# A change to a kernel

A Trainium2 kernel in Tile. Each change is traced through the code before it is run; then its result is given, and at the end why.

## The inputs

From the reference program:

~~~python
D_MODEL = 1024
BATCH = 1
SEQ = 1024
DEPTH = 1
SSM_WIDTH = D_MODEL // 2
SSM_GROUP = 16
SSM_GROUPS = SSM_WIDTH // SSM_GROUP
SSM_STATE = 64
DT_MIN = 0.001
DT_MAX = 0.1
HEAD_DIM = 64
HEADS_PER_GROUP = 4
ATTN_PATTERNS = ((128, 1), (512, 4), (2048, 16))
N_HEADS = HEADS_PER_GROUP * len(ATTN_PATTERNS)
ATTN_WIDTH = N_HEADS * HEAD_DIM
ATTN_OUT_WIDTH = HEADS_PER_GROUP * HEAD_DIM
ROPE_THETA = 10000.0
N_BRANCHES = 2
IN_WIDTH = SSM_WIDTH + 3 * ATTN_WIDTH + N_BRANCHES * D_MODEL
D_FF = -(-8 * D_MODEL // (3 * 256)) * 256
CONV_WIDTH = 3
LN_EPS = 1e-5
NEG_INF = -1e30
DEEPNORM_ALPHA = (2 * DEPTH) ** 0.25
DEEPNORM_BETA = (8 * DEPTH) ** -0.25
kernel_name = "hybrid_s5_dilated_attn_convffn_deepnorm"
~~~

The reference program's inputs, by name, type and shape:

~~~text
x: float32 [1, 1024, 1024]
positions: int32 [1, 1024]
w_in: float32 [1, 1024, 4864]
b_in: float32 [1, 4864]
ssm_lam_re: float32 [1, 2, 32, 64]
ssm_lam_im: float32 [1, 2, 32, 64]
ssm_log_dt: float32 [1, 2, 32]
ssm_b_re: float32 [1, 2, 32, 64, 16]
ssm_b_im: float32 [1, 2, 32, 64, 16]
ssm_c_re: float32 [1, 2, 32, 16, 64]
ssm_c_im: float32 [1, 2, 32, 16, 64]
ssm_d: float32 [1, 512]
w_glu_v: float32 [1, 512, 1024]
w_glu_g: float32 [1, 512, 1024]
w_attn_br: float32 [1, 256, 1024]
w_out: float32 [1, 1024, 1024]
ln1_g: float32 [1, 1024]
ln1_b: float32 [1, 1024]
w_up: float32 [1, 1024, 5632]
conv_w: float32 [1, 3, 5632]
conv_b: float32 [1, 5632]
w_down: float32 [1, 2816, 1024]
ln2_g: float32 [1, 1024]
ln2_b: float32 [1, 1024]
~~~

## The kernel

This version passes the check below. Parts that the changes do not touch are left out, as marked.

~~~python
import math
from contextlib import ExitStack
import numpy as np
import concourse.bass as bass
from concourse import mybir
F32 = mybir.dt.float32
F32R = mybir.dt.float32r
I32 = mybir.dt.int32
AF = mybir.ActivationFunctionType
ALU = mybir.AluOpType
PSUM = bass.MemoryType.PSUM
DRAM = bass.MemoryType.DRAM
P = 128
S = 1024
D = 1024
KT = 8
NG = 32
NST = 64
NCH = 16
SSMW = 512
HD = 64
NFF = 22
ALPHA = 2.0 ** 0.25
EPS = 1e-5
RMAGIC = 12582912.0
NEG = -1e30
TCK = {"schedule_with_timeline_sim": True}
DILS = (1, 4, 16)
LAG = 3
GATES0 = 8
KEEP = 5
def _parts(value, bits, n):
    out, rest = [], value
    for _ in range(n - 1):
        e = math.floor(math.log2(abs(rest))) - bits + 1
        p = math.floor(rest / 2.0 ** e) * 2.0 ** e
        out.append(p)
        rest -= p
    out.append(float(np.float32(rest)))
    return out
PI_PARTS = _parts(math.pi, 8, 4)
TWO_PI_PARTS = [2.0 * p for p in PI_PARTS]
INV_PI = float(np.float32(1.0 / math.pi))
INV_2PI = float(np.float32(0.5 / math.pi))
TWO_PI_DN = float(np.nextafter(np.float32(2.0 * math.pi), np.float32(0)))
if TWO_PI_DN * 0.5 > math.pi:
    TWO_PI_DN = float(np.nextafter(np.float32(TWO_PI_DN), np.float32(0)))
PI_DN = float(np.nextafter(np.float32(math.pi), np.float32(0)))
_OUTS = [((S, D), "float32")]
# ... lines 50 to 67 left out
def prepare(inp):
# ... lines 69 to 77 left out
    def ftiles(m):
        n = m.shape[1] // P
        return c(m.reshape(-1, P, n, P).transpose(2, 1, 0, 3).reshape(n, P, -1))
    o["wq"] = ftiles(w[:, 512:1280])
    o["wk"] = ftiles(w[:, 1280:2048])
# ... lines 83 to 89 left out
    o["lam"] = c(np.tile(np.concatenate(lam, axis=1), (2, 1)))
# ... lines 91 to 107 left out
class K:
    def __init__(self, tc, A, out, dbg=None):
        self.tc, self.nc, self.A, self.out, self.dbg = tc, tc.nc, A, out, dbg or {}
        self.pinned = False
    def pool(self, name, bufs, space=bass.MemoryType.SB, side=None):
        return self.tc.tile_pool(name=name, bufs=bufs, space=space, side=side, reuse_waits="tile")
    def tt(self, out, a, b, op, eng=None):
        (eng or self.nc.vector).tensor_tensor(out, a, b, op)
    def ts(self, out, a, s1, op0, s2=None, op1=None, eng=None):
        e = eng or self.nc.vector
        if op1 is None:
            e.tensor_scalar(out, a, s1, None, op0)
        else:
            e.tensor_scalar(out, a, s1, s2, op0, op1)
    def stt(self, out, a, s, b, op0, op1):
        self.nc.vector.scalar_tensor_tensor(out, a, s, b, op0, op1)
    def act(self, out, a, f, **kw):
        self.nc.scalar.activation(out, a, f, **kw)
    def split(self, raw, hi, lo, lo_eng):
        self.act(hi, raw, AF.Copy)
        lo_eng.tensor_tensor(lo, raw, hi.bitcast(F32), ALU.subtract)
    def load_w(self, src, eng=None, keep=None):
        nc, r = self.nc, self.ring
        raw = r.tile([P, 1024], F32, tag="raw", name="raw")
        nc.sync.dma_start(raw, src)
        if keep:
            self.n_kept = getattr(self, "n_kept", 0) + 1
        hi, lo = ((keep.tile([P, 1024], F32R, name=f"w{t}{self.n_kept}") if keep else r.tile([P, 1024], F32R, tag=t, name=f"w{t}"))
                  for t in ("hi", "lo"))
        self.split(raw, hi, lo, eng or nc.gpsimd)
        return hi, lo
    def mm(self, *args, **kw):
        self.pin(self.nc.tensor.matmul(*args, **kw))
    def transpose(self, out, a):
        self.pin(self.nc.tensor.transpose(out, a, self.ident))
    def pin(self, ins):
        if self.pinned:
            self.tc.keep_in_program_order(ins)
    def mm3_steps(self, ps, terms):
        n = len(terms)
        for i, (ah, al, bh, bl) in enumerate(terms):
            self.mm(ps, ah, bh, start=(i == 0), stop=False)
            yield
            self.mm(ps, ah, bl, start=False, stop=False)
            yield
            self.mm(ps, al, bh, start=False, stop=(i == n - 1))
            yield
    def mm3(self, ps, terms):
        for _ in self.mm3_steps(ps, terms):
            pass
    def rint(self, out, a):
        self.ts(out, a, RMAGIC, ALU.add, RMAGIC, ALU.subtract)
    def run(self, upto="all"):
        tc, nc, A = self.tc, self.nc, self.A
        with ExitStack() as ctx:
            cst = ctx.enter_context(self.pool("cst", 1))
            self.ring = ctx.enter_context(self.pool("ring", 3))
            dram = ctx.enter_context(tc.tile_pool(name="dram", bufs=1, space=DRAM))
            self.gd = [dram.tile([P, S], F32, name=f"gd{i}") for i in range(16)]
            self.qkd = [dram.tile([192, S], F32, name=f"qkd{i}") for i in range(12)]
            self.csd = [dram.tile([P, 256], F32, name=f"csd{i}") for i in range(3)]
            self.vd = [dram.tile([S, 256], F32, name=f"vd{i}") for i in range(3)]
            self.zd = [dram.tile([P, 1024], F32, name=f"zd{i}") for i in range(4)]
            self.hd = [dram.tile([P, D], F32, name=f"hd{i}") for i in range(8)]
            self.kd = [dram.tile([P, 240], F32, name=f"kd{i}") for i in range(8)]
            self.atd = [dram.tile([S, 264], F32, name=f"atd{i}") for i in range(2)]
            cbig = cst.tile([P, 320 + 3 * P], F32, name="cbig")
            self.csm = csm = cst.tile([P, 8], F32, name="csm")
# ... lines 176 to 183 left out
            with ExitStack() as cx:
# ... lines 185 to 188 left out
                for k in range(KT):
                    self.xh.append(xp.tile([P, S], F32R, name=f"xh{k}"))
                    self.xl.append(xp.tile([P, S], F32R, name=f"xl{k}"))
# ... lines 192 to 195 left out
                        self.feature_tile(A["wk"][2 * gi + pr], self.bq[:, 6 + 2 * gi + pr:7 + 2 * gi + pr], self.qkd[6 + 2 * gi + pr])
# ... lines 197 to 202 left out
                def gates():
                    for i in range(GATES0, 16):
                        yield from self.feature_steps(A["wg"][i], self.bg[:, i:i + 1], self.gd[i], i == 15)
                self.attention_phase(atp, gates(), (16 - GATES0) * 48)
            mp = right.enter_context(self.pool("mp", 1, side="right"))
            self.mh = mp.tile([P, KT, S], F32R, name="mh")
            self.ml = mp.tile([P, KT, S], F32R, name="ml")
# ... lines 210 to 212 left out
    def feature_tile(self, *args):
        for _ in self.feature_steps(*args):
            pass
    def feature_steps(self, src, bias, dst, last=False):
        nc = self.nc
        wh, wl = self.load_w(src)
        wh, wl = (t.rearrange("p (k f) -> p k f", k=KT) for t in (wh, wl))
        cols = [slice(512 * h, 512 * h + 512) for h in range(2)]
        pss = [self.psg.tile([P, 512], F32, tag="a", name="psg") for _ in range(2)]
        steps = [self.mm3_steps(pss[h], [(wh[:, k], wl[:, k], self.xh[k][:, cols[h]], self.xl[k][:, cols[h]]) for k in range(KT)])
                 for h in range(2)]
        if last:
            for _ in range(KT):
                for st in steps:
                    for _ in range(3):
                        next(st)
                        yield
        for h in range(2):
            c, ps = cols[h], pss[h]
            yield from steps[h]
            o = self.gsb.tile([P, 512], F32, tag="g", name="gout")
# ... lines 234 to 241 left out
    def v_tiles(self, gi):
        nc = self.nc
        wv = [self.load_w(self.A["wv"][gi, q]) for q in range(2)]
        wv = [[t.rearrange("p (k f) -> p k f", k=4) for t in w] for w in wv]
        for i in range(0, 8, 2):
            o = self.gsb.tile([P, 2, 256], F32, tag="g", name="vout")
            ps = self.psg.tile([P, 2, 256], F32, tag="a", name="psv")
            for e in range(2):
                c = slice(P * (i + e), P * (i + e) + P)
                self.mm3(ps[:, e], [(self.xh[k][:, c], self.xl[k][:, c], wv[k // 4][0][:, k % 4], wv[k // 4][1][:, k % 4])
                                    for k in range(KT)])
            self.tt(o, ps, self.bv[:, 256 * gi:256 * gi + 256].unsqueeze(1).to_broadcast([P, 2, 256]), ALU.add)
            nc.sync.dma_start(self.vd[gi][P * i:P * i + 2 * P, :].rearrange("(e p) f -> p e f", e=2), o)
    def ssm_phase(self, cs, bp):
        tc, nc, A = self.tc, self.nc, self.A
        co = cs.enter_context(self.pool("co", 1))
        self.utm = co.tile([P, NG, 8, NCH], F32, name="utm")
        wts = {}
        with self.pool("xraw", 1) as xr:
            raws = []
            for q in range(2):
                rw = xr.tile([P, 1024], F32, name=f"rawu{q}")
                raws.append(rw)
                for a in range(4):
                    kt = 4 * q + a
                    c = slice(256 * a, 256 * a + 256)
                    nc.sync.dma_start(rw[:, c], A["wu"][0, q][:, c])
                    rx = xr.tile([P, S], F32, name=f"rawx{kt}")
                    raws.append(rx)
                    if kt == 0:
                        for h in range(2):
                            cc = slice(512 * h, 512 * h + 512)
                            nc.sync.dma_start(rx[:, cc], A["xT"][kt][:, cc])
                    else:
                        nc.sync.dma_start(rx, A["xT"][kt])
            bud = co.tile([P, 2, SSMW], F32, name="bud")
            lam = co.tile([P, 2, 64], F32, name="lam")
            ldt = co.tile([P, 64], F32, name="ldt")
# ... lines 280 to 282 left out
            for q in range(2):
                hi = self.ring.tile([P, 1024], F32R, tag="hi", name="uhi")
                lo = self.ring.tile([P, 1024], F32R, tag="lo", name="ulo")
                wts[0, q] = hi, lo
                for a in range(4):
                    kt = 4 * q + a
                    c = slice(256 * a, 256 * a + 256)
                    nc.vector.tensor_copy(hi[:, c], raws[5 * q][:, c])
                    self.tt(lo[:, c], raws[5 * q][:, c], hi[:, c].bitcast(F32), ALU.subtract)
                    for h in range(2 if kt == 0 else 1):
                        cc = slice(512 * h, 512 * h + 512) if kt == 0 else slice(0, S)
                        self.split(raws[5 * q + 1 + a][:, cc], self.xh[kt][:, cc], self.xl[kt][:, cc], nc.vector)
        nc.sync.dma_start(self.cbig, A["cbig"])
# ... lines 296 to 298 left out
        bqg = bp.tile([P, 28], F32, name="bqg")
        self.bq, self.bg = bqg[:, 0:12], bqg[:, 12:28]
        self.bv = bp.tile([P, 768], F32, name="bvt")
# ... lines 302 to 304 left out
        with self.pool("psu", 4, space=PSUM) as psu:
            def evac(s2, half, ps):
                c = slice(256 * half, 256 * half + 256)
                for j in range(2):
                    self.tt(self.utm[:, 16 * half:16 * half + 16, 2 * s2 + j], ps[:, j].rearrange("p (g c) -> p g c", c=NCH),
                            bub[:, c].rearrange("p (g c) -> p g c", c=NCH), ALU.add)
            def lhs(t, kt, s):
                return t[kt][:, 7 - s::8]
            ps = [psu.tile([P, 2, 256], F32, tag="u", name=f"psu{i}") for i in range(4)]
            for kt in range(8):
                wh, wl = (t.rearrange("p (a n) -> p a n", a=4)[:, kt % 4] for t in wts[0, kt // 4])
                for s in range(8):
                    o = ps[s // 2][:, s % 2]
                    a, b = lhs(self.xh, kt, s), lhs(self.xl, kt, s)
                    st = kt == 0 and s % 2 == 0
                    nc.tensor.matmul(o, a, wh, start=st, stop=False, skip_group_check=True)
                    nc.tensor.matmul(o, a, wl, start=False, stop=False, skip_group_check=True)
# ... lines 322 to 324 left out
            for q in range(2):
                wts[1, q] = self.load_w(A["wu"][1, q])
            for s2 in range(4):
                pt = psu.tile([P, 2, 256], F32, tag="u", name="psu_b")
                for j in range(2):
                    terms = []
                    for kt in range(8):
                        wh, wl = (t.rearrange("p (a n) -> p a n", a=4)[:, kt % 4] for t in wts[1, kt // 4])
                        s = 2 * s2 + j
                        terms.append((lhs(self.xh, kt, s), lhs(self.xl, kt, s), wh, wl))
# ... lines 335 to 341 left out
        for cb in range(4):
            z = self.late.tile([P, 8, P], F32, tag="z", name="z", bufs=1)
# ... lines 344 to 347 left out
            for h in range(2):
                zt = self.late.tile([P, 4, P], F32, tag="zt", name="zt", bufs=1)
                pt = pst.tile([P, 4, P], F32, tag="t", name="psz")
# ... lines 351 to 354 left out
    def coefficients(self, co, lre, lim, ldt):
        ts, tt, stt = self.ts, self.tt, self.stt
        nc = self.nc
        n_ = [0]
        def t(shape=(P, 64), dt=F32):
            n_[0] += 1
            return self.tmp.tile(list(shape), dt, tag=f"c{n_[0]}", name=f"c{n_[0]}")
        self.tmpx = self.pool("ctmp", 1, side="right")
        self.tmp = self.tmpx.__enter__()
        def exp_parts(x0, lo, hi, need_e, need_m1):
# ... lines 365 to 367 left out
            self.rint(n, n)
            stt(r, n, -0.693359375, x, ALU.mult, ALU.add)
            stt(r, n, 2.12194440e-4, r, ALU.mult, ALU.add)
            ts(p, r, 1.0 / 362880.0, ALU.mult)
            for k in (40320.0, 5040.0, 720.0, 120.0, 24.0, 6.0):
                stt(p, p, 1.0 / k, r, ALU.add, ALU.mult)
            stt(p, p, 0.5, r, ALU.add, ALU.mult)
            tt(em, p, r, ALU.mult)
            tt(em, em, r, ALU.add)
# ... lines 377 to 381 left out
            for src, dst in ((n1, s1), (n, s2)):
                ts(dst, src, 127.0, ALU.add, 8388608.0, ALU.mult)
                nc.vector.tensor_copy(ii, dst)
                nc.vector.tensor_copy(dst, ii.bitcast(F32))
            e = m1 = None
            if need_e:
                e = t()
                stt(e, em, 1.0, s1, ALU.add, ALU.mult)
                tt(e, e, s2, ALU.mult)
            if need_m1:
# ... lines 392 to 406 left out
        self.rho = co.tile([P, 64], F32, name="rho")
        nc.vector.tensor_copy(self.rho, e8)
        n, r, r2, e, d = t(), t(), t(), t(), t()
        ts(n, y, INV_PI, ALU.mult)
        self.rint(n, n)
        stt(r, n, -PI_PARTS[0], y, ALU.mult, ALU.add)
        stt(r, n, -PI_PARTS[1], r, ALU.mult, ALU.add)
        rl = t()
        nc.vector.memset(rl, 0.0)
# ... lines 416 to 430 left out
        for k in (13, 11, 9, 7, 5, 3):
            sg = 1.0 if (k // 2) % 2 == 0 else -1.0
            stt(sn, sn, sg / f(k), r2, ALU.add, ALU.mult)
        stt(sn, sn, 1.0, r, ALU.add, ALU.mult)
        ts(cn, r2, 1.0 / f(16), ALU.mult)
        for k in (14, 12, 10, 8, 6, 4, 2):
            sg = 1.0 if (k // 2) % 2 == 0 else -1.0
            stt(cn, cn, sg / f(k), r2, ALU.add, ALU.mult)
        ts(cn, cn, 1.0, ALU.add)
        s2, cx, am1, ar, ai = t(), t(), t(), t(), t()
        stt(s2, sn, 2.0, sn, ALU.mult, ALU.mult)
        ts(cx, s2, -1.0, ALU.mult, 1.0, ALU.add)
        tt(am1, em1, cx, ALU.mult)
        tt(am1, am1, s2, ALU.subtract)
        ts(ar, am1, 1.0, ALU.add)
        stt(ai, sn, 2.0, cn, ALU.mult, ALU.mult)
        tt(ai, ai, ex, ALU.mult)
        den, kr, ki, q = t(), t(), t(), t()
# ... lines 449 to 460 left out
        self.fh = fh = co.tile([P, 64], F32, name="fh")
        self.fl = fl = co.tile([P, 64], F32, name="fl")
        ts(fh, r, INV_PI, ALU.mult)
        ts(fh, fh, 192.0, ALU.add, 192.0, ALU.subtract)
        for part in PI_PARTS:
            stt(r, fh, -part, r, ALU.mult, ALU.add)
        tt(r, r, rl, ALU.add)
        ts(fl, r, INV_PI, ALU.mult)
        for z in (fh, fl):
            ts(z[:, 32:64], z[:, 32:64], -1.0, ALU.mult)
        self.pk = [co.tile([P, 8, 64], F32, name=f"pk{i}") for i in range(2)]
        self.pq = [co.tile([P, 9, 64], F32, name=f"pq{i}") for i in range(2)]
        up, dn = slice(0, 64), slice(64, 128)
        a0, b0 = self.pk[0][:, 0], self.pk[1][:, 0]
        nc.vector.tensor_copy(a0[up], kr[up])
# ... lines 476 to 490 left out
        self.rotary_tables(t)
        self.tmpx.__exit__(None, None, None)
    def rotary_tables(self, t):
        nc, ts = self.nc, self.ts
# ... lines 495 to 502 left out
        for part in TWO_PI_PARTS:
            self.stt(an, nn, -part, an, ALU.mult, ALU.add)
        ts(an, an, PI_DN, ALU.min, -PI_DN, ALU.max)
        for i, z in ((1, -1.0), (2, 1.0)):
# ... lines 507 to 513 left out
    def ssm_u8(self, b, blk, pst, dsk):
        nc = self.nc
        pt = pst.tile([P, 4, P], F32, tag="t", name="psu8")
        for g in range(4):
            nc.tensor.transpose(pt[:, g], self.utm[:, 4 * b + g].rearrange("p s c -> p (s c)"), self.ident)
        u8 = self.late.tile([P, 4, P], F32, tag="u8", name="u8")
        self.act(u8, pt, AF.Copy)
        du = self.late.tile([P, 4, 8, NCH], F32, tag="du", name="du")
        dv = dsk[:, 64 * b:64 * b + 64].rearrange("p (g c) -> p g c", g=4).unsqueeze(2).to_broadcast([P, 4, 8, NCH])
        nc.gpsimd.tensor_tensor(du, self.utm[:, 4 * b:4 * b + 4], dv, ALU.mult)
        return u8, du
    def ssm_block(self, b, blk, pst, pss, psy, u8, du, zv):
        nc, tt, ts = self.nc, self.tt, self.ts
        gp = nc.gpsimd
        up, dn = slice(0, 64), slice(64, 128)
        sgn = self.csm[:, 2:3]
        bc = blk.tile([P, 4, 2, 4, NCH], F32, tag="bc", name="bc")
        for h in range(2):
            nc.scalar.dma_start(bc[64 * h:64 * h + 64].rearrange("p a d g c -> p (a d g c)"), self.A["bc"][b])
        X, CA, XB = {}, {}, {}
        for d in range(2):
            c0 = 32 * d + 4 * b
            cols = slice(c0, c0 + 4)
            def outer(pw, vec, m, rev):
                v = pw[:, ::-1] if rev else pw
                v = v[:, 0:m, cols].rearrange("p l g -> p g l").unsqueeze(3)
                w = bc[:, vec, d].unsqueeze(2)
                return v.to_broadcast([P, 4, m, NCH]), w.to_broadcast([P, 4, m, NCH])
            for which, m, pw, v1, v2 in ((0, 8, self.pk, 0, 1), (1, 9, self.pq, 2, 3)):
                o = (self.late if which else blk).tile([P, 4, m, NCH], F32, tag=f"X{which}{d}", name=f"X{which}{d}", bufs=1 + which)
                q = blk.tile([P, 4, 9, NCH], F32, tag="Xq", name="Xq", bufs=1)[:, :, 0:m]
# ... lines 545 to 554 left out
            xb = blk.tile([P, 4, 2, NCH], F32, tag=f"XB{d}", name=f"XB{d}", bufs=1)
# ... lines 556 to 558 left out
        pk = pst.tile([P, 4, P], F32, tag="t", name="psk")
# ... lines 560 to 564 left out
        kp = blk.tile([P, 240], F32, tag="kp", name="kp", bufs=1)
# ... lines 566 to 569 left out
        M = self.late.tile([P, 4, P], F32, tag="M", name="M")
# ... lines 571 to 574 left out
        for d in range(2):
            pt = pst.tile([P, 4, P], F32, tag="t", name="pst")
            for g in range(4):
                nc.tensor.transpose(pt[:, g], X[d][:, g].rearrange("p a c -> p (a c)"), self.ident)
            win[d] = blk.tile([P, 4, P], F32, tag=f"win{d}", name=f"win{d}", bufs=1)
            self.act(win[d], pt, AF.Copy)
        st = {}
        for d in range(2):
            c0 = 32 * d + 4 * b
            k8 = self.k8.unsqueeze(1).to_broadcast([P, 4, P])
            fh = self.fh[:, c0:c0 + 4].unsqueeze(2).to_broadcast([P, 4, P])
            fl = self.fl[:, c0:c0 + 4].unsqueeze(2).to_broadcast([P, 4, P])
            th = blk.tile([P, 4, P], F32, tag="th", name="th", bufs=1)
            t2 = blk.tile([P, 4, P], F32, tag="t2", name="t2", bufs=1)
            SS = blk.tile([P, 4, P], F32, tag="SS", name="SS")
# ... lines 590 to 597 left out
            CC = blk.tile([P, 4, P], F32, tag="CC", name="CC")
# ... lines 599 to 601 left out
            ps = pss.tile([P, 4, P], F32, tag="s", name="pss")
            for g in range(4):
                nc.tensor.matmul(ps[:, g], win[d][:, g], u8[:, g], start=True, stop=True)
            w1 = blk.tile([P, 4, P], F32, tag="w1", name="w1")
            w2 = blk.tile([P, 4, P], F32, tag="w2", name="w2")
# ... lines 607 to 611 left out
            for g in range(4):
                rho = self.rho[:, c0 + g:c0 + g + 1].to_broadcast([P, P])
                v = slice(None, None, -1) if d else slice(None)
                nc.vector.tensor_tensor_scan(w[:, g, v], rho, w1[:, g, v], 0.0, ALU.mult, ALU.add)
            tt(w2[up], w[dn], SS[dn], ALU.mult)
            tt(w2[dn], w[up], SS[up], ALU.mult)
            (nc.vector if b == 7 else gp).tensor_tensor(w1, w1, CC, ALU.mult)
            sr = self.late.tile([P, 4, P + 2], F32, tag=f"sr{d}", name=f"sr{d}", bufs=1)
# ... lines 620 to 623 left out
        py = psy.tile([P, 4, P], F32, tag="y", name="psy")
# ... lines 625 to 632 left out
    def attention_phase(self, atp, filler, n_filler):
        tc, nc, A, tt = self.tc, self.nc, self.A, self.tt
        gp = nc.gpsimd
        self.at = atp.tile([P, 2, S], F32, name="at")
        with ExitStack() as cx:
            ac = cx.enter_context(self.pool("ac", 1))
            rp = cx.enter_context(self.pool("rp", 6))
            qp = cx.enter_context(self.pool("qp", 2))
            wk = cx.enter_context(self.pool("awk", 2))
            w3 = cx.enter_context(self.pool("aw3", 3))
            pss = cx.enter_context(self.pool("psS", 2, space=PSUM))
            psp = cx.enter_context(self.pool("psP", 2, space=PSUM))
            pso = cx.enter_context(self.pool("psO", 2, space=PSUM))
            COS = ac.tile([P, S], F32, name="cos")
            SIN = ac.tile([P, S], F32, name="sin")
# ... lines 648 to 651 left out
            def prepare_group(gi):
# ... lines 653 to 655 left out
                for which, off in (("k", 6), ("q", 0)):
                    ro = qp.tile([P, 2, S], F32, tag=which, name=which)
                    for pr in range(2):
                        src = self.qkd[off + 2 * gi + pr]
                        src = src.rearrange("(h r) t -> h r t", h=2)
                        for z in range(2):
                            c = slice(512 * z, 512 * z + 512)
                            qb = rp.tile([P, 512], F32, tag="qb", name="qb")
                            nc.sync.dma_start(qb, src[:, 0:64, c])
                            qs = rp.tile([P, 512], F32, tag="qb", name="qs")
# ... lines 666 to 672 left out
                vt = qp.tile([P, 9, 256], F32, tag="v", name="v")
# ... lines 674 to 688 left out
            for t in range(n_units + 5):
                if t < n_units:
                    gi, i, u = 2 - t // 16, t % 16 // 2, t % 2
                    if t % 16 == 6 and gi > 0:
                        with tc.issue_after(self.rope_load):
                            groups[gi - 1] = prepare_group(gi - 1)
                    if u == 0:
                        st = w3.tile([P, 264], F32, tag="st", name="st")
                        po = pso.tile([P, 4, HD], F32, tag="o", name="pso")
                    parts[t] = self.attend(gi, i, u, groups[gi], st, po, wk, w3, pss, psp)
                for b in (t, t - 1, t - 2, t - 4):
                    if b in parts and next(parts[b], "end") == "end":
                        del parts[b]
                while done < (t + 1) * n_filler // (n_units + 4) and next(filler, "end") != "end":
                    done += 1
            for _ in filler:
                pass
            self.pinned = False
    def attend(self, gi, i, u, group, st, po, wk, w3, pss, psp):
# ... lines 708 to 730 left out
        n = hi - lo
        r = slice(64 * u, 64 * u + 64)
        ps = pss.tile([P, 2, 256], F32, tag="S", name="psS")
        for e in range(2):
            self.mm(ps[:, e, 0:n], q[r, e, q0:q0 + P], k[r, e, lo:hi], start=True, stop=True,
                             skip_group_check=True)
        sm = wk.tile([P, 2, 256], F32, tag="sm", name="sm", bufs=3)
        nm = w3.tile([P, 2], F32, tag="nm", name="nm")
# ... lines 739 to 748 left out
        pp = psp.tile([P, 2, 2, P], F32, tag="p", name="psp")
        pt = w3.tile([P, 2, 2, P], F32, tag="pt", name="pt")
        for e in range(2):
            for ci, (c0, cn, _) in enumerate(chunks):
                self.transpose(pp[0:cn, ci, e], sm[:, e, c0:c0 + cn])
        ranges = ([(slice(0, len(chunks)), chunks[0][1])] if len({cn for _, cn, _ in chunks}) == 1 else
                  [(slice(ci, ci + 1), cn) for ci, (_, cn, _) in enumerate(chunks)])
        for cs, cn in ranges:
            if u == 0:
# ... lines 758 to 761 left out
        for e in range(2):
            h = u + 2 * e
            for ci, (c0, cn, vi) in enumerate(chunks):
                self.mm(po[:, h], pt[0:cn, ci, e], vt[0:cn, vi, HD * h:HD * h + HD],
                                 start=(ci == 0), stop=(ci == len(chunks) - 1), skip_group_check=True)
        if u == 0:
            return
        if d != 1:
            self.act(st[:, 0:256], po.rearrange("p h e -> p (h e)"), AF.Copy)
            dst = self.atd[gi - 1]
            if d == 4:
# ... lines 773 to 777 left out
        else:
            acc = self.combine(i, st, po, wk, w3)
            yield
            self.attention_out(i, acc, psp)
    def combine(self, i, st, po, wk, w3):
        nc, tt = self.nc, self.tt
        scale = HD ** -0.5
        og = wk.tile([P, 2, 264], F32, tag="og", name="og", bufs=1)
        for g in range(2):
            nc.sync.dma_start(og[:, g], self.atd[g][P * i:P * i + P, :])
        mx = w3.tile([P, 4], F32, tag="mx", name="mx")
        tt(mx, st[:, 256:260], og[:, 0, 256:260], ALU.max)
        tt(mx, mx, og[:, 1, 256:260], ALU.max)
        e = w3.tile([P, 3, 4], F32, tag="e", name="e")
        dn = w3.tile([P, 3, 4], F32, tag="dn", name="dn")
# ... lines 793 to 803 left out
        acc = wk.tile([P, 4, HD], F32, tag="acc", name="acc", bufs=1)
        t2 = wk.tile([P, 4, HD], F32, tag="acc2", name="acc2", bufs=1)
        def w(g):
            return e[:, g].unsqueeze(2).to_broadcast([P, 4, HD])
        tt(acc, po, w(0), ALU.mult)
        for g in (1, 2):
            tt(t2, src[g][:, 0:256].rearrange("p (h e) -> p h e", h=4), w(g), ALU.mult)
            tt(acc, acc, t2, ALU.add)
        return acc
    def attention_out(self, i, acc, psp):
        ps = psp.tile([P, 512], F32, tag="p", name="psat")
        for j in range(2):
            self.transpose(ps[:, P * j:P * j + P], acc[:, 2 * j:2 * j + 2].rearrange("p h e -> p (h e)"))
        c = slice(P * i, P * i + P)
        v = ps[:, 0:256].rearrange("p (j t) -> p j t", j=2)
        self.act(self.at[:, :, c], v, AF.Copy)
    def layer_norm(self, r, g, b, wk, done, cols=(slice(0, 512), slice(512, 1024))):
        nc = self.nc
        st = wk.tile([P, 4, 6], F32, tag="bst", name="bst")
        n = len(cols)
        for h, c in enumerate(cols):
            nc.vector.bn_stats(st[:, h], r[:, c])
        mv = wk.tile([P, 2], F32, tag="mv", name="mv")
        nc.vector.bn_aggr(mv, st[:, 0:n])
        sd = wk.tile([P, 1], F32, tag="sd", name="sd")
        self.act(sd, mv[:, 1:2], AF.Sqrt, bias=self.csm[:, 5:6])
        nc.vector.reciprocal(sd, sd)
        for h in range(2):
            c = slice(512 * h, 512 * h + 512)
            self.stt(r[:, c], r[:, c], mv[:, 0:1], g[:, c], ALU.subtract, ALU.mult)
            self.stt(r[:, c], r[:, c], sd, b[:, c], ALU.mult, ALU.add)
            done(h, c)
    def mix_phase(self):
        nc, A, tt = self.nc, self.A, self.tt
        with ExitStack() as cx:
# ... lines 839 to 841 left out
            zp = cx.enter_context(self.pool("zp", 2))
            wk = cx.enter_context(self.pool("gwk", 2))
            pa = cx.enter_context(self.pool("pa", 3, space=PSUM, side="right"))
            zh, zl = [], []
            for cb in range(4):
                zh.append(zt.tile([P, S], F32R, name=f"zh{cb}"))
                zl.append(zt.tile([P, S], F32R, name=f"zl{cb}"))
            ath = zt.tile([P, 2, S], F32R, name="ath")
            atl = zt.tile([P, 2, S], F32R, name="atl")
            first = self.load_w(A["wglu"][0])
            zi = []
            for cb in range(4):
                zi.append((zp if cb % 2 == 0 else self.ring).tile([P, S], F32, tag="zi" if cb % 2 == 0 else "raw", name="zi"))
                nc.sync.dma_start(zi[cb], self.zd[cb])
            for h in range(2):
                for cb in range(4):
# ... lines 858 to 861 left out
                    else:
                        self.act(a, v, AF.Copy)
                    tt(b, v, a.bitcast(F32), ALU.subtract, nc.gpsimd if cb % 2 else None)
            sp, ab = {}, {}
            def glu(j):
                wh, wl = first if j == 0 else self.load_w(A["wglu"][j])
                wh, wl = (t.rearrange("p (k f) -> p k f", k=8) for t in (wh, wl))
                for h in range(2):
                    c = slice(512 * h, 512 * h + 512)
                    sg = wk.tile([P, 512], F32, tag="sg", name="sg", bufs=3)
                    nc.sync.dma_start(sg, self.gd[j][:, c])
                    self.act(sg, sg, AF.Sigmoid)
                    ps = {}
                    for m in (1, 0):
                        ps[m] = self.psg.tile([P, 512], F32, tag="a", name=f"psv{m}")
                        self.mm3(ps[m], [(wh[:, 4 * m + k], wl[:, 4 * m + k], zh[k][:, c], zl[k][:, c]) for k in range(4)])
                    gg = wk.tile([P, 512], F32, tag="gg", name="gg")
                    self.act(gg, ps[1], AF.Sigmoid)
                    tt(gg, ps[0], gg, ALU.mult)
                    sp[j, h] = spp.tile([P, 512], F32, tag="sp", name="sp")
                    nc.gpsimd.tensor_tensor(sp[j, h], gg, sg, ALU.mult)
            def mix(j):
                if j % 4 == 0:
                    raw = self.ring.tile([P, 1024], F32, tag="raw", name="abr")
                    nc.sync.dma_start(raw, A["wab"][j // 4])
                    ah = abp.tile([P, 4, 2, P], F32R, name="abh")
                    al = abp.tile([P, 4, 2, P], F32R, name="abl")
                    self.split(raw, ah.rearrange("p a b f -> p (a b f)"), al.rearrange("p a b f -> p (a b f)"), nc.gpsimd)
                    ab[0] = ah, al
                if j == 0:
                    for h in range(2):
                        c = slice(512 * h, 512 * h + 512)
                        self.split(self.at[:, :, c], ath[:, :, c], atl[:, :, c], nc.vector)
                ah, al = ab[0]
                for h in range(2):
                    c = slice(512 * h, 512 * h + 512)
                    ga = wk.tile([P, 512], F32, tag="ga", name="ga", bufs=3)
                    nc.sync.dma_start(ga, self.gd[8 + j][:, c])
                    self.act(ga, ga, AF.Sigmoid)
                    pb = pa.tile([P, 512], F32, tag="a", name="psab")
                    self.mm3(pb, [(ah[:, j % 4, k], al[:, j % 4, k], ath[:, k, c], atl[:, k, c]) for k in range(2)])
                    tt(ga, pb, ga, ALU.mult)
                    nc.gpsimd.tensor_tensor(ga, ga, sp[j, h], ALU.add)
                    self.split(ga, self.mh[:, j, c], self.ml[:, j, c], nc.vector)
            for j in range(KT + LAG):
                if j < KT:
                    glu(j)
                if j >= LAG:
                    mix(j - LAG)
    def ffn(self, right):
        tc, nc, A, tt = self.tc, self.nc, self.A, self.tt
        mh, ml = self.mh, self.ml
        with ExitStack() as ch:
            chh = ExitStack()
            hp = chh.enter_context(self.pool("hp", 1))
            hh = hp.tile([P, KT, S], F32R, name="hh")
            hl = hp.tile([P, KT, S], F32R, name="hl")
            with ExitStack() as cx:
                wk = cx.enter_context(self.pool("owk", 4))
                lw = cx.enter_context(self.pool("lw", 1))
                pt = cx.enter_context(self.pool("ptr", 2, space=PSUM))
                po = [cx.enter_context(self.pool(f"po{z}", 1, space=PSUM)) for z in range(6)]
                bank = {0: 0, 1: 2, 2: 4, 3: 0, 4: 2, 5: 4, 6: 0, 7: 2}
                gb = lw.tile([P, 2, D], F32, name="lngb")
                for z in range(2):
                    nc.sync.dma_start(gb[:, z], A["ln"][z:z + 1].partition_broadcast(P))
                for tiles in ((0, 1, 2), (3, 4, 5), (6, 7)):
                    ps = {(i, n): po[bank[i] + n].tile([P, 512], F32, tag="o", name="pso") for i in tiles for n in range(2)}
                    w = {}
                    for k, i in self.order(KT, tiles):
                        if k not in w:
                            w[k] = self.load_w(A["wo"][k], nc.vector if k % 4 == 3 else None)
                        self.mm_rows(ps, i, k, KT, mh[:, k, P * i:P * i + P], ml[:, k, P * i:P * i + P], w[k])
                    for i in tiles:
                        r = wk.tile([P, D], F32, tag="r", name="r")
                        nc.sync.dma_start(r, A["x"][P * i:P * i + P, :])
                        for n in range(2):
                            c = slice(512 * n, 512 * n + 512)
                            self.stt(r[:, c], r[:, c], ALPHA, ps[i, n], ALU.mult, ALU.add)
                        def transposed(q, c):
                            nc.sync.dma_start(self.hd[i][:, c], r[:, c])
                            tr = pt.tile([P, 4, P], F32, tag="t", name="ptr")
                            for j in range(4):
                                k = 4 * q + j
                                nc.tensor.transpose(tr[:, j], r[:, P * k:P * k + P], self.ident)
                            v = [m[:, 4 * q:4 * q + 4, P * i:P * i + P] for m in (hh, hl)]
                            self.act(v[0], tr, AF.Copy)
                            tt(v[1], tr, v[0].bitcast(F32), ALU.subtract)
                        self.layer_norm(r, gb[:, 0], gb[:, 1], wk, transposed)
            right.close()
            gp_ = ch.enter_context(self.pool("gpool", 1, side="right"))
            G = gp_.tile([P, NFF, S], F32, name="G")
            with ExitStack() as cu:
                wk = cu.enter_context(self.pool("uwk", 2))
                cwp = cu.enter_context(self.pool("cwp", 1))
                pu = [cu.enter_context(self.pool(f"pu{z}", 1, space=PSUM)) for z in range(4)]
                cw = cwp.tile([P, NFF * 8], F32, name="cwt")
                nc.scalar.dma_start(cw, A["cw"])
                for j in range(NFF):
                    ws, ps, cv = [], [], []
                    for m in range(2):
                        wh, wl = self.load_w(A["wup"][j, m])
                        ws.append([t.rearrange("p (k f) -> p k f", k=KT) for t in (wh, wl)])
                        ps.append(pu[(3, 1, 2, 0)[(2 * j + m) % 4]].tile([P, S], F32, tag="u", name="psup"))
                    for h in range(2):
                        c = slice(512 * h, 512 * h + 512)
                        for m in range(2):
                            wh, wl = ws[m]
                            self.mm3(ps[m][:, c], [(wh[:, k], wl[:, k], hh[:, k, c], hl[:, k, c]) for k in range(KT)])
                    for m in range(2):
                        w0 = 8 * j + 4 * m
                        y = wk.tile([P, S], F32, tag=f"cv{m}", name="cv")
                        self.act(y, ps[m], AF.Identity, scale=cw[:, w0 + 1:w0 + 2], bias=cw[:, w0 + 3:w0 + 4])
                        self.stt(y[:, 1:S], ps[m][:, 0:S - 1], cw[:, w0:w0 + 1], y[:, 1:S], ALU.mult, ALU.add)
                        self.stt(y[:, 0:S - 1], ps[m][:, 1:S], cw[:, w0 + 2:w0 + 3], y[:, 0:S - 1], ALU.mult, ALU.add)
                        cv.append(y)
                    self.act(cv[0], cv[0], AF.Gelu)
                    tt(G[:, j], cv[0], cv[1], ALU.mult)
            chh.close()
            with ExitStack() as cd:
                wk = cd.enter_context(self.pool("dwk", 2))
                lw = cd.enter_context(self.pool("lw2", 1))
                po = [cd.enter_context(self.pool(f"po{z}", 1, space=PSUM)) for z in range(8)]
                gb = lw.tile([P, 2, D], F32, name="lngb2")
                for z in range(2):
                    nc.sync.dma_start(gb[:, z], A["ln"][2 + z:3 + z].partition_broadcast(P))
                bank = {0: 0, 1: 6, 2: 2, 3: 4, 4: 0, 5: 6, 6: 2, 7: 4}
                kept = {}
                for tiles in ((0, 1, 2), (3, 4, 5), (6, 7)):
                    ps = {(i, n): po[bank[i] + n].tile([P, 512], F32, tag="o", name="pso2") for i in tiles for n in range(2)}
                    wd = P * len(tiles)
                    t0 = P * tiles[0]
                    w = {}
                    def operands(k):
                        if k in w:
                            return w[k]
                        if k < NFF - KEEP:
                            wts = self.load_w(A["wd"][k], nc.vector if len(tiles) == 2 and k % 3 == 2 else None)
                        else:
                            if k not in kept:
                                kept[k] = self.load_w(A["wd"][k], None, lw)
                            wts = kept[k]
                        if k == 0 and t0 == 0:
                            a = self.ring.tile([P, 384], F32R, tag="hi", name="ghi0")
                            b = self.ring.tile([P, 384], F32R, tag="lo", name="glo0")
                        else:
                            a = wk.tile([P, 384], F32R, tag="ghi", name="ghi", bufs=KEEP + 1)
                            b = wk.tile([P, 384], F32R, tag="glo", name="glo", bufs=KEEP + 1)
                        self.split(G[:, k, t0:t0 + wd], a[:, 0:wd], b[:, 0:wd], nc.vector)
                        w[k] = wts, a, b
                        return w[k]
                    def rows(i, k, cols=(slice(0, 512), slice(512, 1024))):
                        wts, a, b = operands(k)
                        c = slice(P * (i - tiles[0]), P * (i - tiles[0]) + P)
                        self.mm_rows(ps, i, k, NFF, a[:, c], b[:, c], wts, cols)
                    end = range(NFF - KEEP, NFF)
                    for k, i in self.order(NFF - KEEP, tiles, KEEP):
                        rows(i, k)
                    for i in tiles:
                        cut = (0, 512, 768, 1024) if i == 7 else (0, 512, 1024)
                        cols = [slice(c0, c1) for c0, c1 in zip(cut, cut[1:])]
                        if i == 7:
                            for c in cols:
                                for k in end:
                                    rows(i, k, (c,))
                        else:
                            for k in end:
                                rows(i, k)
                        r = wk.tile([P, D], F32, tag="r2", name="r2")
                        nc.sync.dma_start(r, self.hd[i])
                        for c in cols:
                            self.stt(r[:, c], r[:, c], ALPHA, ps[i, c.start // 512][:, c.start % 512:(c.stop - 1) % 512 + 1], ALU.mult, ALU.add)
                        def store(h, c):
                            nc.sync.dma_start(self.out[P * i:P * i + P, c], r[:, c])
                        self.layer_norm(r, gb[:, 0], gb[:, 1], wk, store, cols)
    @staticmethod
    def order(n, tiles, after=0):
        for k0 in range(0, n, 2):
            ks = range(k0, min(k0 + 2, n))
            if k0 == 0 or (k0 + 2 >= n and not after):
                yield from ((k, i) for i in tiles for k in ks)
            else:
                yield from ((k, i) for k in ks for i in tiles)
    def mm_rows(self, ps, i, k, n, ah, al, w, cols=(slice(0, 512), slice(512, 1024))):
        mm = self.nc.tensor.matmul
        for c in cols:
            o = ps[i, c.start // 512][:, c.start % 512:(c.stop - 1) % 512 + 1]
            mm(o, ah, w[0][:, c], start=(k == 0), stop=False, skip_group_check=True)
            mm(o, ah, w[1][:, c], start=False, stop=False, skip_group_check=True)
            mm(o, al, w[0][:, c], start=False, stop=(k == n - 1), skip_group_check=True)
def kernel(**inputs):
    import concourse.bacc as bacc
    import concourse.tile as tile
    from concourse.bass_utils import run_bass_kernel_spmd
    arrays = prepare(inputs)
    nc = bacc.Bacc("TRN2", target_bir_lowering=False, num_devices=1)
    A = {n: nc.dram_tensor(n, a.shape, mybir.dt.from_np(a.dtype), kind="ExternalInput").ap() for n, a in arrays.items()}
    shape, dtype = _OUTS[0]
    out = nc.dram_tensor("out_0_dram", shape, mybir.dt.from_np(np.dtype(dtype)), kind="ExternalOutput").ap()
# ... lines 1061 to 1065 left out
~~~

## The check

Each version is built for the chip and then run in the instruction-level simulator with its race detector on. The run must end, and the outputs must be finite and agree with the reference within bounds. A version can fail by a data race, a semaphore race, a deadlock, NaN or inf, wrong values, a read of memory that it has not written, or a refusal by the build. The simulator fills memory that was never written with NaN and refuses most reads of bytes that still belong to an earlier tile. Tile gives a tile its slot at its first write; tiles of one tag take their slots in the order in which the code first writes them, while other ready work may be reordered; a deadlock over slots is found when the kernel is built.

## Change 1, to the kernel above

~~~diff
--- before.py
+++ after.py
@@ -926,18 +926,18 @@
                 for z in range(2):
                     nc.sync.dma_start(gb[:, z], A["ln"][z:z + 1].partition_broadcast(P))
                 for tiles in ((0, 1, 2), (3, 4, 5), (6, 7)):
-                    ps = {(i, n): po[bank[i] + n].tile([P, 512], F32, tag="o", name="pso") for i in tiles for n in range(2)}
+                    halves = [slice(0, 512), slice(512, 1024)]
+                    ps = {(i, c.start): po[bank[i] + n].tile([P, 512], F32, tag="o", name="pso") for i in tiles for n, c in enumerate(halves)}
                     w = {}
                     for k, i in self.order(KT, tiles):
                         if k not in w:
                             w[k] = self.load_w(A["wo"][k], nc.vector if k % 4 == 3 else None)
-                        self.mm_rows(ps, i, k, KT, mh[:, k, P * i:P * i + P], ml[:, k, P * i:P * i + P], w[k])
+                        self.mm_rows(ps, i, k, KT, mh[:, k, P * i:P * i + P], ml[:, k, P * i:P * i + P], w[k], halves)
                     for i in tiles:
                         r = wk.tile([P, D], F32, tag="r", name="r")
                         nc.sync.dma_start(r, A["x"][P * i:P * i + P, :])
-                        for n in range(2):
-                            c = slice(512 * n, 512 * n + 512)
-                            self.stt(r[:, c], r[:, c], ALPHA, ps[i, n], ALU.mult, ALU.add)
+                        for c in halves:
+                            self.stt(r[:, c], r[:, c], ALPHA, ps[i, c.start], ALU.mult, ALU.add)
                         def transposed(q, c):
                             nc.sync.dma_start(self.hd[i][:, c], r[:, c])
                             tr = pt.tile([P, 4, P], F32, tag="t", name="ptr")
@@ -988,19 +988,26 @@
                 bank = {0: 0, 1: 6, 2: 2, 3: 4, 4: 0, 5: 6, 6: 2, 7: 4}
                 kept = {}
                 for tiles in ((0, 1, 2), (3, 4, 5), (6, 7)):
-                    ps = {(i, n): po[bank[i] + n].tile([P, 512], F32, tag="o", name="pso2") for i in tiles for n in range(2)}
+                    cut = {i: (0, 512, 768, 1024) if i == 7 else (0, 512, 1024) for i in tiles}
+                    cut = {i: [slice(c0, c1) for c0, c1 in zip(z, z[1:])] for i, z in cut.items()}
+                    banks = {i: (4, 5, 0) if i == 7 else (bank[i], bank[i] + 1) for i in tiles}
+                    ps = {(i, c.start): po[n].tile([P, 512], F32, tag="o", name="pso2")[:, 0:c.stop - c.start]
+                          for i in tiles for c, n in zip(cut[i], banks[i])}
                     wd = P * len(tiles)
                     t0 = P * tiles[0]
-                    w = {}
+                    w, wts = {}, {}
                     def operands(k):
                         if k in w:
                             return w[k]
-                        if k < NFF - KEEP:
-                            wts = self.load_w(A["wd"][k], nc.vector if len(tiles) == 2 and k % 3 == 2 else None)
-                        else:
-                            if k not in kept:
-                                kept[k] = self.load_w(A["wd"][k], None, lw)
-                            wts = kept[k]
+                        for z in range(k, 3 if k == 0 else k + 1):
+                            if z in wts:
+                                continue
+                            if z < NFF - KEEP:
+                                wts[z] = self.load_w(A["wd"][z], nc.vector if len(tiles) == 2 and z % 3 == 2 else None)
+                            else:
+                                if z not in kept:
+                                    kept[z] = self.load_w(A["wd"][z], None, lw)
+                                wts[z] = kept[z]
                         if k == 0 and t0 == 0:
                             a = self.ring.tile([P, 384], F32R, tag="hi", name="ghi0")
                             b = self.ring.tile([P, 384], F32R, tag="lo", name="glo0")
@@ -1008,20 +1015,18 @@
                             a = wk.tile([P, 384], F32R, tag="ghi", name="ghi", bufs=KEEP + 1)
                             b = wk.tile([P, 384], F32R, tag="glo", name="glo", bufs=KEEP + 1)
                         self.split(G[:, k, t0:t0 + wd], a[:, 0:wd], b[:, 0:wd], nc.vector)
-                        w[k] = wts, a, b
+                        w[k] = wts[k], a, b
                         return w[k]
-                    def rows(i, k, cols=(slice(0, 512), slice(512, 1024))):
-                        wts, a, b = operands(k)
+                    def rows(i, k, cols=None):
+                        wk_, a, b = operands(k)
                         c = slice(P * (i - tiles[0]), P * (i - tiles[0]) + P)
-                        self.mm_rows(ps, i, k, NFF, a[:, c], b[:, c], wts, cols)
+                        self.mm_rows(ps, i, k, NFF, a[:, c], b[:, c], wk_, cols or cut[i])
                     end = range(NFF - KEEP, NFF)
                     for k, i in self.order(NFF - KEEP, tiles, KEEP):
                         rows(i, k)
                     for i in tiles:
-                        cut = (0, 512, 768, 1024) if i == 7 else (0, 512, 1024)
-                        cols = [slice(c0, c1) for c0, c1 in zip(cut, cut[1:])]
                         if i == 7:
-                            for c in cols:
+                            for c in cut[i]:
                                 for k in end:
                                     rows(i, k, (c,))
                         else:
@@ -1029,11 +1034,11 @@
                                 rows(i, k)
                         r = wk.tile([P, D], F32, tag="r2", name="r2")
                         nc.sync.dma_start(r, self.hd[i])
-                        for c in cols:
-                            self.stt(r[:, c], r[:, c], ALPHA, ps[i, c.start // 512][:, c.start % 512:(c.stop - 1) % 512 + 1], ALU.mult, ALU.add)
+                        for c in cut[i]:
+                            self.stt(r[:, c], r[:, c], ALPHA, ps[i, c.start], ALU.mult, ALU.add)
                         def store(h, c):
                             nc.sync.dma_start(self.out[P * i:P * i + P, c], r[:, c])
-                        self.layer_norm(r, gb[:, 0], gb[:, 1], wk, store, cols)
+                        self.layer_norm(r, gb[:, 0], gb[:, 1], wk, store, cut[i])
     @staticmethod
     def order(n, tiles, after=0):
         for k0 in range(0, n, 2):
@@ -1042,10 +1047,10 @@
                 yield from ((k, i) for i in tiles for k in ks)
             else:
                 yield from ((k, i) for k in ks for i in tiles)
-    def mm_rows(self, ps, i, k, n, ah, al, w, cols=(slice(0, 512), slice(512, 1024))):
+    def mm_rows(self, ps, i, k, n, ah, al, w, cols):
         mm = self.nc.tensor.matmul
         for c in cols:
-            o = ps[i, c.start // 512][:, c.start % 512:(c.stop - 1) % 512 + 1]
+            o = ps[i, c.start]
             mm(o, ah, w[0][:, c], start=(k == 0), stop=False, skip_group_check=True)
             mm(o, ah, w[1][:, c], start=False, stop=False, skip_group_check=True)
             mm(o, al, w[0][:, c], start=False, stop=(k == n - 1), skip_group_check=True)
~~~

### Trace

1. The diff, hunk by hunk.
 - (a) Output projection in `ffn`: `halves` is introduced, `ps` is keyed `(i, c.start)`, and `halves` is passed to `mm_rows`. It touches pools `po0`..`po5`, tag "o".
 - (b) Same phase, evacuation: `ps[i, c.start]` replaces `ps[i, n]`.
 - (c) Down projection: `cut`, `banks` and `ps` are built per tile. Tile 7 now has three PSUM tiles on pools 4, 5 and 0, each sliced to its column width.
 - (d) `operands`: a dict `wts` is added. At k = 0 the weights of z = 0, 1, 2 are all loaded before `a` and `b`. It touches the ring tags "raw", "hi", "lo" (3 slots each) and `wk` tags "ghi", "glo".
 - (e) `rows`: `cols=None` falls back to `cut[i]`; the local is named `wk_`.
 - (f) Final loop and evacuation: `cut[i]` replaces the local `cols`.
 - (g) `mm_rows`: `cols` becomes required and `o = ps[i, c.start]`.

2. Hunks (a), (b): are the keys and widths the same as before? `halves` starts are 0 and 512, and `enumerate` gives n = 0, 1. So tile 0 takes pools 0, 1 under keys (0, 0), (0, 512); tile 1 takes 2, 3; tile 2 takes 4, 5; tile 7 takes 2, 3. `mm_rows` writes `ps[i, 0]` with `w[0][:, 0:512]` and `ps[i, 512]` with `w[0][:, 512:1024]`, each 512 fp32, one bank. The evacuation reads the same two keys. The old expression gave `[:, 0:512]` of the same tiles, so the addresses are unchanged. The inner name `c` in the comprehensions does not leak. `layer_norm` here uses its own default `cols`.

3. Hunk (c), PSUM for group (6, 7). `cut[6]` is (0:512, 512:1024) on pools 2, 3. `cut[7]` is (0:512, 512:768, 768:1024), and `banks[7]` is (4, 5, 0). Each tile is [P, 512] fp32, a whole 2 KiB bank, sliced to 512, 256 and 256. Is pool 0 still held? Its tenants are tile 0 (group 1), tile 4 (group 2), then tile 7's third piece. Tile 4's last reader is the `self.stt(... ps[i, c.start] ...)` of the second trip, which depends only on tile 4's own 22 k-steps, all issued on TensorE before group 3. Pools 4 and 5 were tile 3's. No tenant waits on a later one, so this part does not cycle.

4. Accumulation flags for tile 7. Now `start=(k == 0)` is issued three times, once per piece. Would the second start wipe the bits of the first? The Trainium skill's PSUM page says a starting matmul clears written-bits over the whole bank of the quadrants it writes. The pieces at 512 and 768 would have collided inside one bank, but they sit on pools 5 and 0. Each bank gets exactly one start, so the sums are kept. `stop` at k = 21 comes in the final loop for each piece.

5. Hunks (e), (f), (g): `rows(i, k)` uses `cut[i]`, and `rows(i, k, (c,))` passes one slice of `cut[7]`, whose `c.start` is a key of `ps`. The only callers of `mm_rows` are the two in `ffn`, and both pass `cols`. `layer_norm` with `cut[7]` takes three `bn_stats` rows of a [P, 4, 6] tile. Its `done` slices stay 512 wide. No key is missing.

6. Hunk (d), the operand order, run by hand. Group 1: tiles (0, 1, 2), `t0 = 0`. `order(17, tiles, 5)` with k0 = 0 yields (0, 0), (1, 0), (0, 1), (1, 1), (0, 2), (1, 2). The first call is `rows(0, 0)`, hence `operands(0)`. `for z in range(k, 3 if k == 0 else k + 1)` is 0, 1, 2. All are below 17, so each runs `self.load_w(A["wd"][z], ...)` with `keep=None`, and that calls `r.tile([P, 1024], F32R, tag=t, ...)` for "hi" and "lo" on the ring. `self.ring` is `self.pool("ring", 3)`, so each tag has 3 slots. After z = 2 the "hi" tag holds hi0, hi1, hi2, once the up-projection's earlier tenants have drained.

7. Next in the same call: `if k == 0 and t0 == 0:` is true, so `a = self.ring.tile([P, 384], F32R, tag="hi", name="ghi0")`. That is a fourth "hi" tile, first written by `self.split(G[:, 0, 0:384], a[:, 0:wd], ...)` after hi0..hi2. Does one of those three slots come free before `a` is written?
 - hi0 is read by the k = 0 matmuls `mm(o, ah, w[0][:, c], ...)`, whose `ah` is `a[:, c]`. They cannot run before `a` is written.
 - hi1 is read by the k = 1 matmuls. Those add into the same banks (start=False) after the k = 0 matmuls of the same tile, and the first matmul in the stream, (0, 0), needs `a`.
 - hi2 is read by k = 2 matmuls, later still and on the same banks.
 So `a` waits for a slot whose release waits for matmuls that wait for `a`.

8. Could the slot be found elsewhere? The "hi" tiles of the up-projection (22 · 2 loads) are older tenants. They free the slots that hi0..hi2 take, and first writes of one tag go in code order, so `ghi0` cannot overtake hi1 or hi2. Neither `ring.tile` call passes `bufs`, so the count stays 3, and the 384-column shape shares the tag's slots. The same holds for "lo": lo0..lo2 fill its slots and `glo0` is the fourth.

9. Comparison with the passing order resolves the count. There `operands(0)` loaded hi0, then `ghi0`; `operands(1)` loaded hi1 as the third; `operands(2)` loaded hi2 as the fourth, which takes a slot after the k = 0 matmuls of all three tiles, already issuable. Three slots sufficed only because `ghi0` came second. The added loop puts two more tenants in front of it.

10. The other groups. For `t0` = 384 and 768, `a` comes from `wk` "ghi" with KEEP + 1 = 6 slots. Three prefetched weights fill the ring, and hi3 at k = 3 waits for hi0, whose k = 0 readers are already issuable. There is no cycle. `wts` is reset per group, `kept` is not, and z = 17..21 are loaded once into `lw`. `w[k] = wts[k], a, b` finds its key each time.

11. Weighing. Bank moves, flags and keys close. The slot cycle of steps 6 to 8 lies in group 1, rests on printed lines alone, and holds on every schedule. It should be met while the kernel is being built, before any value is computed. The forecast is a deadlock over the ring's "hi" slots, with "lo" in the same state.

Verdict before the run: it deadlocks (chance of passing: 3 in 100).

### Result

The version deadlocked.

~~~text
DeadlockException: Deadlock detected!
Tile r2_11438 (needed by I-11439, InstDMACopy from kernel.py::1036) is waiting for a slot of tag 'r2' (without tag= or offset=, a tile's tag is its name) of pool 'dwk' (bufs=2); all of that tag's slots are held by r2_11342, r2_11390.
Tile ghi0_10804 (needed by I-10806, InstActivation from kernel.py::125) is waiting for a slot of tag 'hi' of pool 'ring' (bufs=3); all of that tag's slots are held by whi_10788, whi_10794, whi_10800.
Tile ghi_10988 (needed by I-10990, InstActivation from kernel.py::125) is waiting for a slot of tag 'ghi' (without tag= or offset=, a tile's tag is its name) of pool 'dwk' (bufs=6); all of that tag's slots are held by ghi_10814, ghi_10848, ghi_10876, ghi_10904, ghi_10932, ghi_10960.
Tile raw_10954 (needed by I-10955, InstDMACopy from kernel.py::132) is waiting for a slot of tag 'raw' (without tag= or offset=, a tile's tag is its name) of pool 'ring' (bufs=3); all of that tag's slots are held by raw_10870, raw_10898, raw_10926.
If the tiles on a line above must be live at the same time, raise bufs= for their tag or give some of them another tag.
  line 1066, in kernel: with tile.TileContext(nc, **TCK) as tc:
~~~

## Trying a fix

Steps 6 to 8 found it: `ghi0_10804` waits for "hi" of `ring` (bufs=3), held by whi_10788, whi_10794 and whi_10800, the prefetched k = 0, 1, 2. The other lines follow. The first group's prefetch must leave `ghi0` and `glo0` one slot each: two weights there, three elsewhere.

~~~diff
--- before.py
+++ after.py
@@ -1000,5 +1000,5 @@
                         if k in w:
                             return w[k]
-                        for z in range(k, 3 if k == 0 else k + 1):
+                        for z in range(k, (2 if t0 == 0 else 3) if k == 0 else k + 1):
                             if z in wts:
                                 continue
~~~

In the first group hi0, hi1 and `ghi0` fill the three slots, likewise for "lo". The fourth tenant, hi2, takes a slot after the k = 0 matmuls, which now have all their operands. Later groups prefetch three weights but keep `a` and `b` in `wk`, with six slots. No space is added. A fault hidden in the new PSUM banks remains possible, but pool 0 is free of tile 4 before tile 7 writes it. Chance of passing: 93 in 100.

The patched version passed the check.

The pass confirms that the cycle over "hi" is gone and that the check meets no second fault behind it, the new PSUM banks included. The patched version was not run on a chip. The patch cures the fault: two weights and `ghi0` fit three slots. It gives up the early load of the third weight in the first group. Taking `a` and `b` from `wk` there is another place to mend, untested.

## Why change 1 failed

The rule that decides the case is stated with the check: tiles of one tag are first written in code order, so `ghi0` cannot overtake weights loaded ahead of it. A slot frees only when its holder's readers are done, and every matmul that reads these weights needs `ghi0` or follows in the same PSUM tile a matmul that does. Before the change, `operands(0)` loaded one weight ahead of `ghi0`, which left it a slot.

On a chip. The build stops while the instructions are being ordered, so no program exists and nothing reaches a chip.

The trace in hindsight. The forecast was right. Steps 6 to 8 decided it and hold; the message prints the same tag and holders for "hi". Step 9 is too narrow where it says that three slots sufficed only because `ghi0` came second: in the patched version `ghi0` comes third, behind two weights, and three slots suffice. Step 3 says that the last reader of tile 4 depends only on the matmuls of that tile, but `self.stt` also reads `r` and so waits for its load from `self.hd[i]`. That load waits on nothing of group 3, so the conclusion of step 3 stands. That "lo" is in the same state, as steps 8 and 11 have it, follows from the same count but is not printed in the message. The patched version keeps the prefetch of three weights that step 10 cleared for the later groups, and the bank moves and start flags of steps 3 and 4, and it passed with them.

To carry over. When a change moves first writes ahead of another tile of the same tag, as a prefetch loop does, count that tag's tenants up to the first consumer against `bufs`, and check whether any holder can be released without the tile still waiting. Do so separately for the trip that takes its tile from the shared ring.
